# A change to a kernel

A Trainium2 kernel in Tile for eight cores. Each change is traced through the code before it is run; then its result is given, and at the end why.

## The inputs

From the reference program:

~~~python
D_MODEL = 1024
BATCH = 1
SEQ = 512
DEPTH = 1
HEAD_DIM = 64
N_HEADS_SB = 8
N_HEADS_FOX = 8
D_SB = N_HEADS_SB * HEAD_DIM
D_FOX = N_HEADS_FOX * HEAD_DIM
D_MIX = D_SB + D_FOX
D_IN = 3 * D_SB + 3 * D_FOX + N_HEADS_FOX
D_FF = 2816
D_PLE = 256
BLOCK_Q = 128
EPS = 1e-6
FFN_RES_WEIGHT = 0.5
FORGET_BIAS_INIT = 3.0
kernel_name = "hybrid_stickbreak_fox_macaron_block"
_drawn_inputs = setup_float32
def setup_float32(seed: int = 0) -> dict:
    key = jax.random.key(0)
    ks = iter(jax.random.split(key, 32))
    def dense(shape, fan_in):
        return jax.random.normal(next(ks), (DEPTH,) + shape, jnp.float32) * (fan_in ** -0.5)
    def gain(dim):
        return 1.0 + 0.02 * jax.random.normal(next(ks), (DEPTH, dim), jnp.float32)
    inp = {}
    inp["x"] = jax.random.normal(next(ks), (BATCH, SEQ, D_MODEL), jnp.float32)
    inp["p"] = jax.random.normal(next(ks), (DEPTH, BATCH, SEQ, D_PLE), jnp.float32)
    inp["ffn1_pre_g"] = gain(D_MODEL)
    inp["ffn1_w_gate"] = dense((D_MODEL, D_FF), D_MODEL)
    inp["ffn1_w_up"] = dense((D_MODEL, D_FF), D_MODEL)
    inp["ffn1_w_down"] = dense((D_FF, D_MODEL), D_FF)
    inp["ffn1_post_g"] = gain(D_MODEL)
    inp["mix_pre_g"] = gain(D_MODEL)
    inp["w_in"] = dense((D_MODEL, D_IN), D_MODEL)
    inp["b_forget"] = FORGET_BIAS_INIT + 0.5 * jax.random.normal(next(ks), (DEPTH, N_HEADS_FOX), jnp.float32)
    inp["sb_group_g"] = gain(D_SB)
    inp["fox_group_g"] = gain(D_FOX)
    inp["w_out"] = dense((D_MIX, D_MODEL), D_MIX)
    inp["mix_post_g"] = gain(D_MODEL)
    inp["ffn2_pre_g"] = gain(D_MODEL)
    inp["ffn2_w_gate"] = dense((D_MODEL, D_FF), D_MODEL)
    inp["ffn2_w_up"] = dense((D_MODEL, D_FF), D_MODEL)
    inp["ffn2_w_down"] = dense((D_FF, D_MODEL), D_FF)
    inp["ffn2_post_g"] = gain(D_MODEL)
    inp["ple_pre_g"] = gain(D_MODEL)
    inp["w_ple_gate"] = dense((D_MODEL, D_MODEL), D_MODEL)
    inp["w_ple_proj"] = dense((D_PLE, D_MODEL), D_PLE)
    inp["ple_post_g"] = gain(D_MODEL)
    return inp
def setup_float32(seed=0):
    import zlib
    import numpy as np
    out = dict(_drawn_inputs(seed))
    spreads = {}
    factors = {'ffn1_pre_g': 3.938,
     'ffn1_post_g': 5.565,
     'mix_pre_g': 3.333,
     'sb_group_g': 23.919,
     'fox_group_g': 24.442,
     'mix_post_g': 12.32,
     'ffn2_pre_g': 24.019,
     'ffn2_post_g': 37.685,
     'ple_pre_g': 33.9,
     'ple_post_g': 24.111}
    for name, (base, spread) in spreads.items():
        noise = np.random.default_rng([zlib.crc32(name.encode()), seed]).standard_normal(out[name].shape)
        drawn = base * np.exp(spread * noise) if base else spread * noise
        out[name] = __import__('jax').numpy.asarray(drawn.astype(out[name].dtype))
    for name, factor in factors.items():
        out[name] = (out[name] * factor).astype(out[name].dtype)
    return out
def setup_inputs():
    return {k: jnp.asarray(v).astype(jnp.bfloat16) for k, v in setup_float32(0).items()}
~~~

## The kernel

This version passes the check below. Parts that the changes do not touch are left out, as marked.

~~~python
import concourse.bass as bass
from concourse import mybir
from concourse.libnrt import PhysicalAddress, get_dma_mask_from_physical, logical_to_physical_core_id
AF = mybir.ActivationFunctionType
ALU = mybir.AluOpType
BF = mybir.dt.bfloat16
F16 = mybir.dt.float16
F32 = mybir.dt.float32
EPS = 1e-6
ACT_SCALE = 2.0 ** -6
NEG = -1.0e30
AGC = {1: ((0, 1), (1, 3), (3, 5), (5, 8)), 2: ((0, 1), (1, 4), (4, 8))}
RSC = ((0, 2), (2, 5), (5, 7), (7, 8))
LN_SET = "natural_log_exp_and_others"
def input_shard_spec():
    a = ("core_a", "core_b", "hbm")
    g = ("core_b", "hbm")
    spec = {
        "x": (None, "core_a", None),
        "p": (None, None, a, None),
        "b_forget": (None, a),
    }
    for n in ("ffn1", "ffn2"):
        spec[n + "_w_gate"] = (None, None, g)
        spec[n + "_w_up"] = (None, None, g)
        spec[n + "_w_down"] = (None, g, None)
    return spec
class Kernel:
    def __init__(self, tc, ins, outs, pool, pp):
        self.tc, self.nc, self.ins, self.out = tc, tc.nc, ins, outs[0]
        self.pool, self.pp = pool, pp
        self.n = 0
    def sb(self, shape, dt, name, tag=None):
        return self.pool.tile(shape, dt, name=name, tag=tag or name)
    def after(self, later, earlier):
        self.tc.add_manual_dep(
            later.ins,
            earlier.ins.name,
            mybir.DependencyInfo(mybir.DependencyClass.Sync, mybir.DependencyReason.DATA),
            reason="load order",
        )
    def mm(self, out, lhsT, rhs, start, stop, share=False):
        return self.nc.tensor.matmul(out, lhsT, rhs, start=start, stop=stop, skip_group_check=share)
    def buffers(self):
        sb = self.sb
        self.B = [self.pp.tile([128, 512], F32, name=f"bank{i}") for i in range(8)]
        self.rs = {}
        self.ag = {}
        for n in (1, 2):
            self.rs[n] = [sb([128, 4, b - a, 64], F16, f"rsin{n}_{a}") for a, b in RSC]
        self.ag[1] = [sb([128, b - a, 8, 64], F16, f"agin1_{a}") for a, b in AGC[1]]
        self.ag[2] = [sb([128, 4, b - a, 64], F16, f"agin2_{a}") for a, b in AGC[2]]
        self.oin = sb([128, 8, 64], F16, "oin")
        self.fin = [sb([128, 8, 256], BF, f"fin{i}") for i in range(2)]
    def shared(self):
        t = self.rs[1] + self.ag[1] + [self.oin] + self.ag[2] + self.rs[2] + self.fin
        return [x[:] for x in t]
    def consts(self):
        nc, sb = self.nc, self.sb
        g = nc.gpsimd
        self.identb = sb([128, 128], BF, "identb")
        self.ident = sb([128, 128], F16, "ident")
        self.onesb = sb([128, 128], BF, "onesb")
        self.blkb = sb([128, 128], BF, "blkb")
        self.eps = sb([128, 1], F32, "eps")
        self.epss = sb([128, 1], F32, "epss")
        self.un = sb([128, 128], F16, "un")
        self.negones = sb([128, 128], F16, "negones")
        self.masksb = sb([128, 128], BF, "masksb")
        self.maskfx = sb([128, 128], BF, "maskfx")
        self.tri = sb([128, 512], F16, "tri")
        self.one32 = sb([1, 1], F32, "one32")
        nc.vector.memset(self.one32[:], 1.0)
        v = nc.vector
        v.memset(self.eps[:], EPS)
        v.memset(self.epss[:], EPS * ACT_SCALE * ACT_SCALE)
        self.wrm = sb([128, 512], BF, "wrm")
        self.twosb = sb([128, 128], BF, "twosb")
        self.ones32 = sb([128, 128], F32, "ones32")
        v.memset(self.onesb[:], 1.0)
        v.memset(self.wrm[:], 0.0)
        v.memset(self.ident[:], 1.0)
        v.memset(self.twosb[:], 2.0)
        v.memset(self.ones32[:], 1.0)
        def sel(t, base, mult, step, op, fill, n=128):
            g.affine_select(out=t, in_=t, pattern=[[step, n]], compare_op=op, fill=fill, base=base, channel_multiplier=mult)
        sel(self.ident[:], 0, 1, -1, ALU.is_equal, 0.0)
        v.tensor_copy(self.identb[:], self.ident[:])
    def consts_late(self):
        nc = self.nc
        g, v = nc.gpsimd, nc.vector
        def sel(t, base, mult, step, op, fill, n=128):
            g.affine_select(out=t, in_=t, pattern=[[step, n]], compare_op=op, fill=fill, base=base, channel_multiplier=mult)
        g.memset(self.un[:], -1.0)
        sel(self.un[:], 0, 1, -1, ALU.is_ge, 0.0)
        g.memset(self.negones[:], -1.0)
        g.memset(self.masksb[:], 0.0)
        sel(self.masksb[:], 0, -1, 1, ALU.is_gt, NEG)
        g.memset(self.maskfx[:], 0.0)
        sel(self.maskfx[:], 0, 1, -1, ALU.is_ge, NEG)
        g.memset(self.tri[:], 1.0)
        sel(self.tri[:], 0, -1, 1, ALU.is_ge, 0.0, 512)
        g.memset(self.blkb[:], 0.0)
        g.memset(self.blkb[0:64, 0:64], 1.0)
        g.memset(self.blkb[64:128, 64:128], 1.0)
    def load_first(self):
        nc, sb, ins = self.nc, self.sb, self.ins
        x = ins["x"]
        self.x = [sb([128, 1024], BF, f"x{i}", f"early{i}") for i in range(2)]
        self.gpre = sb([8, 128], BF, "gpre")
        self.wg, self.wu, self.wd = {}, {}, {}
        for c in (slice(0, 512), slice(512, 1024)):
            nc.sync.dma_start(out=self.x[0][:, c], in_=x[0, 0:128, c])
        nc.sync.dma_start(out=self.x[1][:], in_=x[0, 128:256, :])
        nc.sync.dma_start(out=self.gpre[:], in_=ins["ffn1_pre_g"][0, :].rearrange("(k p) -> k p", p=128))
        self.alloc_ffn(1)
        for j in range(4):
            self.load_gu(1, j)
    def alloc_ffn(self, n):
        self.wg[n] = [self.sb([128, 2, 704], BF, f"wg{n}_{j}", f"wg{j}") for j in range(4)]
        self.wu[n] = [self.sb([128, 2, 704], BF, f"wu{n}_{j}", f"wu{j}") for j in range(4)]
        self.wd[n] = self.sb([128, 6, 1024], BF, f"wd{n}", "wd")
    def load_gu(self, n, j, gate=True, up=True):
        r = slice(j * 256, (j + 1) * 256)
        for name, w, on in (("gate", self.wg, gate), ("up", self.wu, up)):
            if on:
                src = self.ins[f"ffn{n}_w_{name}"][0, r, :].rearrange("(k p) f -> p k f", p=128)
                self.nc.sync.dma_start(out=w[n][j][:], in_=src)
    def load_down(self, n, gate=None):
        nc = self.nc
        w = self.ins[f"ffn{n}_w_down"]
        def tiles(k, m):
            return nc.sync.dma_start(out=self.wd[n][:, k:m, :], in_=w[0, k * 128:m * 128, :].rearrange("(k p) f -> p k f", p=128))
        d = tiles(0, 3)
        if gate is not None:
            self.after(d, gate)
        for h in range(2):
            nc.sync.dma_start(out=self.wd[n][h * 64:h * 64 + 64, 5, :], in_=w[0, 640:704, :])
        tiles(3, 5)
    def load_small(self):
        nc, sb, ins = self.nc, self.sb, self.ins
        names = ["ffn1_post_g", "mix_pre_g", "mix_post_g", "ffn2_pre_g", "ffn2_post_g", "ple_pre_g"]
        self.gv = sb([56, 128], BF, "gv")
        for i, n in enumerate(names):
            nc.gpsimd.dma_start(out=self.gv[i * 8:(i + 1) * 8, :], in_=ins[n][0, :].rearrange("(k p) -> k p", p=128))
        nc.gpsimd.dma_start(out=self.gv[48:56, 0:64], in_=ins["sb_group_g"][0, :].rearrange("(k p) -> k p", p=64))
        nc.gpsimd.dma_start(out=self.gv[48:56, 64:128], in_=ins["fox_group_g"][0, :].rearrange("(k p) -> k p", p=64))
        self.bfg = sb([128, 1], BF, "bfg")
        nc.gpsimd.dma_start(out=self.bfg[:], in_=ins["b_forget"][0:1, 0:1].to_broadcast([128, 1]))
    def load_own(self):
        nc, sb = self.nc, self.sb
        self.xo = sb([64, 1024], BF, "xo")
        self.pid = nc.sync.partition_id()
        nc.sync.dma_start(out=self.xo[:], in_=self.ins["x"][0, bass.ds((self.pid % 4) * 64, 64), :])
    def load_win(self, part, gate=None):
        nc, sb, ins = self.nc, self.sb, self.ins
        w = ins["w_in"]
        if part == 0:
            self.wq = sb([128, 8, 385], BF, "wq")
        for s, b in list(enumerate((0, 3, 1, 4, 2, 5)))[part * 4:part * 4 + 4]:
            d = nc.sync.dma_start(
                out=self.wq[:, :, s * 64:(s + 1) * 64],
                in_=w[0, :, bass.ds(self.pid * 64 + b * 512, 64)].rearrange("(k p) f -> p k f", p=128),
            )
            if gate is not None:
                self.after(d, gate)
                gate = None
        if part == 1:
            nc.sync.dma_start(out=self.wq[:, :, 384:385], in_=w[0, :, bass.ds(self.pid + 3072, 1)].rearrange("(k p) f -> p k f", p=128))
    def load_wout(self, gate):
        nc = self.nc
        self.wo = self.sb([128, 8, 1024], BF, "wo")
        w = self.ins["w_out"]
        for h in range(2):
            for s in range(0, 8, 4):
                r = slice(h * 512 + s * 64, h * 512 + (s + 4) * 64)
                d = nc.sync.dma_start(
                    out=self.wo[h * 64:(h + 1) * 64, s:s + 4, :], in_=w[0, r, :].rearrange("(s p) n -> p s n", p=64)
                )
                if h == 0 and s == 0:
                    self.after(d, gate)
    def load_ple(self):
        nc, sb, ins = self.nc, self.sb, self.ins
        self.wpp = sb([128, 2, 1024], BF, "wpp")
        nc.sync.dma_start(out=self.wpp[:], in_=ins["w_ple_proj"][0].rearrange("(k p) f -> p k f", p=128))
        self.gpo = sb([128, 512], BF, "gpo")
        for h in range(2):
            nc.sync.dma_start(
                out=self.gpo[h * 64:(h + 1) * 64, :],
                in_=ins["ple_post_g"][0:1, h * 512:(h + 1) * 512].to_broadcast([64, 512]),
            )
    def load_pleg(self, ks, gate=None):
        nc, sb, ins = self.nc, self.sb, self.ins
        for k in ks:
            t = sb([128, 1024], BF, f"wpg{k}", f"early{k}")
            self.wpg.append(t)
            d = nc.sync.dma_start(out=t[:], in_=ins["w_ple_gate"][0, k * 128:(k + 1) * 128, :])
            if gate is not None:
                self.after(d, gate)
                gate = None
    def rstd(self, out, ss, scale, eps):
        nc = self.nc
        self.n += 1
        t = self.sb([128, ss.shape[1]], F32, f"ln{self.n}")
        nc.scalar.activation(t[:], ss, AF.Ln, bias=eps[:, 0:1], scale=scale)
        nc.scalar.activation(out, t[:], AF.Exp, scale=-0.5)
        return t
    def warm(self, n, bank, cols=512):
        for _ in range(n):
            self.mm(self.B[bank][:, 0:cols], self.onesb[:], self.wrm[:, 0:cols], True, True)
    def prenorm_x(self):
        self.hT = self.sb([128, 8, 256], F16, "hT")
        self.gp = self.sb([128, 8], F32, "gp")
        self.rb = self.sb([128, 256], F32, "rb")
        self.xst = {}
    def stat_x(self, i):
        nc = self.nc
        a = self.sb([128, 1], F32, f"ssa{i}")
        b = self.sb([128, 1], F32, f"ssb{i}")
        j = self.sb([128, 1024], BF, f"junk{i}", f"junk{i % 2}")
        nc.scalar.activation(j[:, 0:512], self.x[i][:, 0:512], AF.Square, accum_out=a[:])
        nc.vector.tensor_tensor_reduce(
            out=j[:, 512:1024], in0=self.x[i][:, 512:1024], in1=self.x[i][:, 512:1024], scale=1.0 / 1024, scalar=EPS,
            op0=ALU.mult, op1=ALU.add, accum_out=b[:],
        )
        self.xst[i] = (a, b)
    def rstd_x(self, bank):
        nc = self.nc
        t = [self.sb([128, 1], F32, f"lnx{i}") for i in range(2)]
        r = [self.sb([128, 1], F32, f"rx{i}") for i in range(2)]
        dg = self.sb([128, 256], F32, "dgx")
        for i in range(2):
            a, b = self.xst[i]
            nc.scalar.activation(t[i][:], a[:], AF.Ln, bias=b[:, 0:1], scale=1.0 / 1024)
        for i in range(2):
            nc.scalar.activation(r[i][:], t[i][:], AF.Exp, scale=-0.5)
        for i in range(2):
            nc.vector.tensor_scalar_mul(dg[:, i * 128:i * 128 + 128], self.ident[:], r[i][:])
        self.dgx, self.rbank = dg, self.B[bank][:, 0:256]
    def spread_x(self):
        self.mm(self.rbank, self.ones32[:], self.dgx[:], True, True)
        self.nc.scalar.copy(self.rb[:], self.rbank)
    XB = (6, 7, 5, 4)
    def trans_x(self, i):
        for k in range(8):
            c = k % 2 * 256 + i * 128
            self.mm(self.B[self.XB[k // 2]][:, c:c + 128], self.x[i][:, k * 128:(k + 1) * 128], self.identb[:], True, True)
    def evac_x(self, k):
        nc, st, c = self.nc, self.B[self.XB[k // 2]], k % 2 * 256
        if k // 2 % 2 == 0:
            nc.scalar.activation(self.hT[:, k, :], st[:, c:c + 256], AF.Copy, scale=self.gp[:, k:k + 1])
        else:
            nc.vector.tensor_scalar_mul(self.hT[:, k, :], st[:, c:c + 256], self.gp[:, k:k + 1])
    def gu(self, n, ks, rhs, ms=range(6), parts=(0, 1)):
        w = (self.wg[n], self.wu[n])
        for k in ks:
            for m in ms:
                b, j, kk = self.B[m], k // 2, k % 2
                for i in parts:
                    if m < 5:
                        self.ffn = self.mm(
                            b[:, i * 256:i * 256 + 256], w[i][j][:, kk, m * 128:m * 128 + 128], rhs(k), k == 0 and i == 0, k == 7, share=True
                        )
                    else:
                        self.mm(b[i * 64:i * 64 + 64, 0:256], w[i][j][:, kk, 640:704], rhs(k), k == 0, k == 7, share=True)
    def silu(self, n, m):
        nc, b = self.nc, self.B[m]
        s = self.sb([128, 256], F16, f"silu{n}_{m}", f"silu{m}")
        p = slice(0, 128) if m < 5 else slice(64, 128)
        gate, up = (b[:, 0:256], b[:, 256:512]) if m < 5 else (b[0:64, 0:256], b[64:128, 0:256])
        if n == 1:
            gs = self.sb([128, 256], F16, f"gs{m}", f"gs{m % 2}")
            q = slice(0, gate.shape[0])
            nc.vector.tensor_mul(gs[q, :], gate, self.rb[q, :])
            gate = gs[q, :]
        nc.scalar.activation(s[p, :], gate, AF.Silu)
        if n == 1:
            z = self.sb([128, 256], F16, f"zs{m}", f"zs{m % 2}")
            (nc.vector if m == 4 else nc.gpsimd).tensor_mul(z[p, :], s[p, :], self.rb[p, :])
            s = z
        return lambda: self.glu(n, m, p, up, s)
    def glu(self, n, m, p, up, s):
        nc = self.nc
        nc.vector.scalar_tensor_tensor(out=self.act[n][m][p, :], in0=up, scalar=ACT_SCALE, in1=s[p, :], op0=ALU.mult, op1=ALU.mult)
        if m == 5:
            nc.vector.tensor_copy(self.act[n][m][0:64, :], self.act[n][m][64:128, :])
    DB = (6, 7, 5, 0, 1, 2, 3, 4)
    def down(self, n, cc, sem0, mid, head):
        nc, B = self.nc, self.B
        nd, nm = head
        def step(d, ms):
            for m in ms:
                p = slice(0, 128) if m < 5 else slice(64, 128) if d % 2 else slice(0, 64)
                self.mm(
                    B[self.DB[d]][:, 0:256], self.wd[n][p, m, d * 128:(d + 1) * 128], self.act[n][m][p, :], m == (0 if d < nd else 5), m == 4
                )
        for d in range(nd):
            step(d, range(nm))
        for d in range(8):
            step(d, range(5, 6))
        sd, c, jobs = None, 0, []
        for d in range(8):
            step(d, range(nm if d < nd else 0, 5))
            a, b = RSC[c]
            if d == a:
                sd = self.sb([128, 4, b - a, 64], F16, f"rsout{n}_{c}", f"rsout{c}")
            src, dst = B[self.DB[d]][:, 0:256].rearrange("p (s t) -> p s t", s=4), sd[:, :, d - a, :]
            if d % 2 == 1:
                self.sent = nc.scalar.copy(dst, src)
            else:
                nc.vector.tensor_copy(dst, src)
            if d == b - 1:
                jobs.append((self.rs[n][c], lambda q, t=sd: t[:, q], cc.sems[sem0 + c]))
                c += 1
                if c == 1:
                    self.exchange(cc, jobs)
                    jobs = []
            if d == 4:
                mid()
        self.exchange(cc, jobs)
    def exchange(self, cc, jobs):
        for arm in self.tc.SwitchCoreId([mybir.EngineType.Pool], n=512):
            rank = arm.logical % 8
            base, me = arm.logical - rank % 4, rank % 4
            phys = [logical_to_physical_core_id(base + q, arm.node_id_4, trn_type="TRN2") for q in range(4)]
# ... lines 326 to 328 left out
            for tile, src, sem in jobs:
# ... lines 330 to 332 left out
                if every[me]:
                    cc.remote_dma_fused([bass.RemoteDMATransfer(dma_engine_mask=every[me], pieces=t)])
                else:
                    for q in range(4):
                        cc.remote_dma_fused([bass.RemoteDMATransfer(dma_engine_mask=mask[me][q], pieces=t[q:q + 1])])
            for tile, src, sem in jobs:
                cc.wait_inc(sem, sum(bin(every[q] or mask[q][me]).count("1") for q in range(4)), acquire=[tile[:]])
    def chain_begin(self, tag, sf, st, gpost, gpp, gsq, xy):
        sb = self.sb
        ch = dict(
            tag=tag, sf=sf, st=st, gpost=gpost, gpp=gpp, gsq=gsq, xy=xy,
            u=sb([128, 8, 64], F16, f"u{tag}"),
            sq=sb([128, 8, 64], BF, f"sq{tag}"),
            xu=sb([128, 8, 64], BF, f"xu{tag}"),
        )
        if gpp is not None:
            ch["ug"] = sb([128, 8, 64], F16, f"ug{tag}")
        return ch
    def scaled(self, out, f, g, k0, k1):
        n = k1 - k0
        k = slice(k0, k1)
        self.nc.vector.tensor_mul(out[:, k, :], f.rearrange("p (k t) -> p k t", k=n), g[:, k].unsqueeze(2).to_broadcast([128, n, 64]))
    def scaled_act(self, out, bank, g, k0, k1):
        for k in range(k0, k1):
            o = (k - k0) * 64
            self.nc.scalar.activation(out[:, k, :], bank[:, o:o + 64], AF.Copy, scale=g[:, k:k + 1])
    def chain_chunk(self, ch, f, k0, k1, late=False):
        nc = self.nc
        k = slice(k0, k1)
        fk = f.rearrange("p (k t) -> p k t", k=k1 - k0)
        if not late:
            nc.scalar.activation(ch["sq"][:, k, :], fk, AF.Square)
        if ch["gpp"] is None:
            self.scaled(ch["u"], f, ch["gpost"], k0, k1)
        nc.vector.tensor_mul(ch["xu"][:, k, :], fk, ch["xy"][:, k, :])
        if ch["gpp"] is not None:
            self.scaled(ch["ug"], f, ch["gpp"], k0, k1)
        if late:
            return lambda: nc.scalar.activation(ch["sq"][:, k, :], fk, AF.Square)
    def sums_f(self, ch, k0, k1):
        for kk in range(k0, k1):
            self.mm(ch["sf"][:, 0:64], self.onesb[:], ch["sq"][:, kk, :], kk == 0, kk == 7)
    def sums_s(self, ch, k0, k1):
        st = ch["st"]
        for kk in range(k0, k1):
            self.mm(st[:, 64:128], ch["gsq"][:, kk:kk + 1].to_broadcast([128, 128]), ch["sq"][:, kk, :], kk == 0, kk == 7, share=True)
        for kk in range(k0, k1):
            self.mm(st[:, 128:192], self.twosb[:], ch["xu"][:, kk, :], False, kk == 7, share=True)
    def chain_end(self, ch, eps, xg, s0, send, early=None):
        nc, sb, tag, st = self.nc, self.sb, ch["tag"], ch["st"]
        v = nc.vector
# ... lines 384 to 386 left out
        nc.scalar.activation(rr[:], ln[:], AF.Exp, scale=-1.0)
        if early is not None:
            early()
        q = [sb([128, 64], F32, f"q{tag}{i}") for i in range(4)]
        w = sb([128, 8, 64], F16, f"w{tag}")
        def wr(a, b):
            v.tensor_mul(w[:, a:b, :], ch["ug"][:, a:b, :], r[:].unsqueeze(1).to_broadcast([128, b - a, 64]))
        pieces = AGC[int(tag[1] != "1") + 1]
        m = pieces[-1][0]
        def add(a, b):
            v.tensor_add(w[:, a:b, :], w[:, a:b, :], xg[:, a:b, :])
# ... lines 398 to 408 left out
        for i, (a, b) in enumerate(pieces):
# ... lines 410 to 412 left out
            send(i, h[:, a:b, :])
        return r, q[3]
    def chain_x(self, ch, r, x):
        nc, sb, tag = self.nc, self.sb, ch["tag"]
        v = nc.vector
        t = sb([128, 8, 64], F16, f"t{tag}")
        xn = sb([128, 8, 64], F32, f"x{tag}")
        v.tensor_mul(t[:], ch["u"][:], r[:].unsqueeze(1).to_broadcast([128, 8, 64]))
        v.tensor_add(xn[:], t[:], x[:])
        return xn
    def times(self, name, x, g, scale=1.0):
        t = self.sb([128, 8, 64], F16, name)
        self.nc.vector.scalar_tensor_tensor(
            out=t[:], in0=x[:], scalar=scale, in1=g.unsqueeze(2).to_broadcast([128, 8, 64]), op0=ALU.mult, op1=ALU.mult
        )
        return t
    def scale_pleg(self, g, ks):
        self.wpgs = [t[:].bitcast(F16) for t in self.wpg]
        for k in ks:
            self.nc.vector.tensor_scalar_mul(self.wpgs[k], self.wpg[k][:], g[:, k:k + 1])
    def gate_mm(self, out, src, ks):
        for k in ks:
            for h in range(2):
                self.mm(
                    out[h * 64:(h + 1) * 64, :], src[:, k, :], self.wpgs[k][:, h * 512:(h + 1) * 512], k == 0, k == 7, share=True
                )
    def back(self, src, dst):
        for k in range(8):
            h = k // 4
            self.mm(dst[h * 64:(h + 1) * 64, (k % 4) * 128:(k % 4 + 1) * 128], src[:, k, :], self.ident[:], True, True)
    def reduce_rs(self, n, c, bank):
        a, b = RSC[c]
        w = (b - a) * 64
        for R in range(4):
            i = self.mm(self.B[bank][:, 0:w], self.ident[:], self.rs[n][c][:, R, :, :], R == 0, R == 3)
            if R == 0:
                self.reduced = i
        return self.B[bank][:, 0:w]
    def gather(self, cc, i, src, sem):
        k = cc.remote_dma_broadcast_einops(self.ag[1][i][:], src, remote_sem=cc.sems[sem], repeat="R p k t -> S p k R t")
        cc.wait_inc(cc.sems[sem], k, acquire=[self.ag[1][i][:]])
    def hk(self, n, k):
        for i, (a, b) in enumerate(AGC[n]):
            if a <= k < b:
                if n == 2:
                    return self.ag[2][i][:, :, k - a, :]
                return self.ag[n][i][:, k - a, :, :].rearrange("p r t -> p (r t)")
    def qkv(self, scale):
        nc, B, sb = self.nc, self.B, self.sb
        def qk(k):
            h = self.hk(1, k)
            self.mm(B[0][:], self.wq[:, k, 0:128], h, k == 0, k == 7)
            self.mm(B[1][:], self.wq[:, k, 128:256], h, k == 0, k == 7)
        def vf(k):
            h = self.hk(1, k)
            for i in range(4):
                bank, o = B[2 + i // 2], (i % 2) * 129
                first = k == 0 and i % 2 == 0
                self.mm(bank[:, o:o + 129], h[:, i * 128:(i + 1) * 128], self.wq[:, k, 256:385], first, k == 7, share=True)
# ... lines 472 to 487 left out
        def zqk(j):
            self.mm(z[j], k[0:64, j * 128:(j + 1) * 128], q[0:64, j * 128:512], j != 3, False, share=True)
        def lqk(i):
            self.mm(L[i], q[64:128, i * 128:(i + 1) * 128], k[64:128, 0:(i + 1) * 128], i != 0, False, share=True)
        def lmask(i):
            self.mm(L[i][:, i * 128:(i + 1) * 128], self.identb[:], self.maskfx[:], False, True, share=True)
        def zmask(j):
            self.mm(z[j][:, 0:128], self.identb[:], self.masksb[:], False, False, share=True)
# ... lines 496 to 525 left out
    def attention(self, gate):
        nc, B, sb = self.nc, self.B, self.sb
# ... lines 528 to 530 left out
        for j in (3, 2, 1, 0):
            for jj in range(3, j, -1):
                self.mm(z[j][:, (jj - j) * 128:], self.negones[:], sp[jj][:], False, False, share=True)
            self.mm(z[j], self.un[:], sp[j][:], False, True, share=True)
        nl, nm, P, ssum = [None] * 4, [None] * 4, [None] * 4, [None] * 4
        for i in (3, 2, 1, 0):
            w = (i + 1) * 128
# ... lines 538 to 541 left out
            )
        dg = {}
        a = [sb([128, 512 - j * 128], F16, f"a{j}") for j in range(4)]
        def aexp(j):
            nc.scalar.activation(a[j][:], z[j], AF.Exp)
# ... lines 547 to 553 left out
        T = [B[0][:, 0:128], *L[1:]]
        osb, ofx = (B[1][0:64, 0:256], B[5][0:64, 0:256]), (B[6][64:128, 0:256], B[7][64:128, 0:256])
        so = sb([128, 8, 64], F16, "so")
        PT = sb([128, 4, 512], F16, "PT")
        def norm(i):
            rc = sb([128, 1], F32, f"rc{i}")
            dg[i] = sb([128, 128], F16, f"dg{i}")
            nc.vector.reciprocal(rc[:], ssum[i][:])
            nc.vector.tensor_scalar_mul(dg[i][:], self.ident[:], rc[:])
            for j in range(i + 1):
                self.mm(T[i][:, j * 128:(j + 1) * 128], P[i][:, j * 128:(j + 1) * 128], dg[i][:], True, True)
        def back(i, eng):
            src = T[i].rearrange("p (j c) -> p j c", c=128)
            dst = PT[:, 0:i + 1, i * 128:(i + 1) * 128]
            if eng is nc.scalar:
                nc.scalar.copy(dst, src)
            else:
                nc.vector.tensor_copy(dst, src)
        def pv(i):
            for j in range(i + 1):
                self.mm(ofx[i // 2][:, i % 2 * 128:i % 2 * 128 + 128], v[:, j, 64:128], PT[:, j, i * 128:(i + 1) * 128], j == 0, j == i)
        gate(range(0, 4))
        norm(3)
        gate(range(4, 5))
        norm(2)
        back(3, nc.vector)
        gate(range(5, 6))
        norm(1)
        pv(3)
        back(2, nc.vector)
        def av(j, n):
            lo = max(j * 128, n * 256)
            self.mm(osb[n][:, lo - n * 256:256], v[:, j, 0:64], a[j][:, lo - j * 128:(n + 1) * 256 - j * 128], j == n * 2 + 1, j == 0, share=True)
        av(3, 1)
        av(2, 1)
# ... lines 589 to 597 left out
        for n in (1, 0):
            nc.scalar.copy(so[0:64, n * 4:n * 4 + 4].rearrange("p s t -> p (s t)"), osb[n])
        pv(1)
        pv(0)
        self.sent = nc.vector.tensor_copy(so[64:128, 0:4].rearrange("p s t -> p (s t)"), ofx[0])
        gate(range(6, 8))
        self.warm(5, 0)
        return so
    def group_norm(self):
        nc, B, sb = self.nc, self.B, self.sb
# ... lines 608 to 618 left out
        for h in range(2):
            k = slice(h * 4, h * 4 + 4)
            nc.vector.tensor_mul(mg[:, k, :], w[:, k, :], r[:].unsqueeze(1).to_broadcast([128, 4, 64]))
        self.mg = mg
    def mix_out(self, c, bank):
        m = self.B[bank][:, 0:128]
        for dd in range(2):
            d = c * 2 + dd
            for s in range(8):
                self.mm(
                    m[:, dd * 64:dd * 64 + 64], self.wo[:, s, d * 128:(d + 1) * 128], self.mg[:, s, :],
                    s == 0 and dd == 0, s == 7, share=True,
                )
        return m
    def run(self, cc):
        nc, B, sb = self.nc, self.B, self.sb
        A, V = nc.scalar, nc.vector
        self.act = {n: [sb([128, 256], F16, f"act{n}_{m}", f"act{m}") for m in range(6)] for n in (1, 2)}
        self.load_first()
        nc.scalar.preload_act_table_set(LN_SET)
        self.consts()
        self.load_small()
        self.prenorm_x()
        self.load_own()
        self.load_down(1)
        self.load_win(0)
        self.wpg = []
        self.warm(3, 0)
        self.warm(1, 0, 256)
        self.trans_x(0)
        self.stat_x(0)
        self.warm(1, 0, 384)
        self.mm(B[1][:, 0:8], self.gpre[:], self.identb[0:8, 0:8], True, True)
        V.tensor_copy(self.gp[:], B[1][:, 0:8])
        self.trans_x(1)
        self.warm(1, 0, 256)
        for k in (0, 2, 1, 3, 4, 6, 5, 7):
            self.evac_x(k)
        self.stat_x(1)
        self.rstd_x(6)
        nc.scalar.preload_act_table(AF.Silu)
        self.consts_late()
        def h1(k):
            return self.hT[:, k, :]
        for ks, ms, part in (
            ((0, 1), range(5), 0), ((0, 1), range(5), 1), ((2, 3), range(5), 0), ((2, 3), range(5), 1), (range(4), (5,), None),
            ((4, 5), range(5), 0), ((4, 5), range(5), 1), (range(4, 8), (5,), None),
        ):
            self.gu(1, ks, h1, ms, (0, 1) if part is None else (part,))
            if part is None and 0 in ks:
                self.spread_x()
        glu = self.silu(1, 5)
        gt = sb([128, 56], F32, "gt")
        xT = sb([128, 8, 64], BF, "xT")
        xsq = sb([128, 8, 64], BF, "xsq")
        s0 = sb([128, 64], F32, "s0")
        xp = B[6][:].rearrange("p (k t) -> p k t", k=8)
        for m in range(5):
            self.gu(1, (6, 7), h1, (m,))
            last, glu = glu, self.silu(1, m)
            last()
            if m == 0:
                self.mm(B[7][:, 0:56], self.gv[:], self.identb[0:56, 0:56], True, True)
                for k in range(8):
                    self.mm(xp[:, k, :], self.xo[:, k * 128:(k + 1) * 128], self.identb[0:64, 0:64], k == 0, k == 7, share=True)
            if m == 1:
                A.copy(gt[:], B[7][:, 0:56])
                A.copy(xT[:], xp)
            if m == 2:
                A.activation(xsq[:], xT[:], AF.Square)
        glu()
        for k in range(8):
            self.mm(B[7][:, 64:128], self.onesb[:], xsq[:, k, :], k == 0, k == 7)
        A.copy(s0[:], B[7][:, 64:128])
        self.gg = gt[:, 48:56]
        g1post, gmpre, gmpost, g2pre, g2post, gppre = (gt[:, i * 8:(i + 1) * 8] for i in range(6))
        for t in (g1post, g2post):
            V.tensor_scalar_mul(t, t, 0.5)
        gpp = [sb([128, 8], F32, f"gpp{i}") for i in range(3)]
        for t, a, b, f in zip(gpp, (g1post, gmpost, g2post), (gmpre, g2pre, gppre), (1.0, 1.0, 0.5)):
            V.scalar_tensor_tensor(out=t[:], in0=a, scalar=f, in1=b, op0=ALU.mult, op1=ALU.mult)
        gph = sb([128, 8], F32, "gph")
        V.tensor_scalar_mul(gph[:], gppre, 0.5)
        gs = sb([128, 56], BF, "gs")
        V.tensor_mul(gs[:], gt[:], gt[:])
        self.negb = sb([128, 1], F32, "negb")
        V.tensor_scalar_mul(self.negb[:], self.bfg[:], -1.0)
        xy = sb([128, 8, 64], F16, "xy0")
        nc.gpsimd.tensor_mul(xy[:], xT[:], g1post.unsqueeze(2).to_broadcast([128, 8, 64]))
        xg = sb([128, 8, 64], F16, "xg0")
        nc.gpsimd.tensor_mul(xg[:], xT[:], gmpre.unsqueeze(2).to_broadcast([128, 8, 64]))
        nc.scalar.preload_act_table_set(LN_SET)
        redb = (6, 0, 1, 7)
        ch = self.chain_begin("f1", B[2], B[3], g1post, gpp[0], gs[:, 0:8], xy)
        def piece(n, c, ch=ch, redb=redb, late=False):
            return self.chain_chunk(ch, self.reduce_rs(n, c, redb[c]), *RSC[c], late=late)
        self.down(1, cc, 0, lambda: piece(1, 0), (4, 3))
        self.load_win(1, self.sent)
        self.load_pleg(range(2))
        for c in range(1, 4):
            piece(1, c)
            if c == 1:
                self.sums_f(ch, 0, 5)
                self.sums_s(ch, *RSC[0])
        self.sums_f(ch, 5, 8)
        self.sums_s(ch, 2, 8)
        self.warm(11, 4)
        r, s0 = self.chain_end(ch, self.epss, xg, s0, lambda i, h: self.gather(cc, i, h, 4 + i))
        for c in range(4):
            self.scaled(ch["u"], B[redb[c]][:, 0:(RSC[c][1] - RSC[c][0]) * 64], g1post, *RSC[c])
        gate = nc.scalar.preload_act_table(AF.Softplus)
        x1 = self.chain_x(ch, r, xT)
        x16 = sb([128, 8, 64], F16, "x16")
        nc.scalar.copy(x16[:], x1[:])
        xg = self.times("xg1", x1, g2pre)
        xy = self.times("xy1", x1, gmpost)
        self.load_pleg(range(2, 8), gate)
        self.scale_pleg(gph, range(2))
        self.qkv(lambda: self.scale_pleg(gph, range(2, 8)))
        self.alloc_ffn(2)
        self.load_wout(gate)
        self.load_gu(2, 0)
        so = self.attention(lambda ks: self.gate_mm(B[3], x16, ks))
        k = cc.remote_dma_broadcast_einops(self.oin[:], so[:], remote_sem=cc.sems[8], rearrange="R p S t -> S p R t")
        cc.wait_inc(cc.sems[8], k, acquire=[self.oin[:]])
        self.prow = sb([64, 256], BF, "prow")
        self.after(nc.sync.dma_start(out=self.prow[:], in_=self.ins["p"][0, 0, :, :]), self.sent)
# ... lines 746 to 749 left out
        self.group_norm()
        A.copy(pas[:], B[3][:])
        self.back(x16, B[1])
        A.copy(x2T[:], B[1][:])
        ch = self.chain_begin("m2", B[0], B[1], gmpost, gpp[1], gs[:, 16:24], xy)
        mb = (4, 5, 2, 3)
        for c in range(4):
# ... lines 757 to 763 left out
        r, s2 = self.chain_end(
            ch, self.eps, xg, s0, lambda i, h: jobs.append((self.ag[2][i], lambda q, h=h: h, cc.sems[9 + i])),
            lambda: [self.scaled_act(ch["u"], B[mb[c]], gmpost, c * 2, c * 2 + 2) for c in (2, 3)],
        )
        self.exchange(cc, jobs)
        pT = sb([128, 2, 64], BF, "pT")
        for j in range(2):
            self.mm(B[7][:, j * 64:j * 64 + 64], self.prow[:, j * 128:(j + 1) * 128], self.identb[0:64, 0:64], True, True)
        A.mul(pT[:], B[7][:, 0:128].rearrange("p (j t) -> p j t", j=2), 0.5)
        self.gate_mm(B[6], ch["u"], range(6))
        for h in range(2):
            self.mm(B[2][h * 64:(h + 1) * 64, 0:1], r[0:1, :], self.ident[0:1, 0:1], True, True, share=True)
            self.mm(B[2][h * 64:(h + 1) * 64, 1:2], s2[0:1, :], self.one32[0:1, 0:1], False, True, share=True)
        rs2 = sb([128, 2], F32, "rs2T")
        self.back(ch["u"], B[7])
        self.gate_mm(B[6], ch["u"], range(6, 8))
        A.copy(rs2[:], B[2][:, 0:2])
        nc.scalar.preload_act_table(AF.Silu)
        x2 = self.chain_x(ch, r, x1)
        xy = self.times("xy2", x2, g2post)
        V.scalar_tensor_tensor(out=pas[:], in0=B[6][:], scalar=rs2[:, 0:1], in1=pas[:], op0=ALU.mult, op1=ALU.add)
        V.scalar_tensor_tensor(out=x2T[:], in0=B[7][:], scalar=rs2[:, 0:1], in1=x2T[:], op0=ALU.mult, op1=ALU.add)
        s2T = sb([128, 1], F32, "s2T")
        V.tensor_scalar(out=s2T[:], in0=rs2[:, 1:2], scalar1=1.0 / 1024, scalar2=EPS, op0=ALU.mult, op1=ALU.add)
        def h2(k):
            return self.hk(2, k)
        self.gu(2, (0, 1), h2, range(5))
        self.load_down(2, self.ffn)
        self.load_ple()
        self.gu(2, (2, 3), h2, range(5))
        self.gu(2, range(8), h2, (5,))
        self.silu(2, 5)()
        for m in range(5):
            self.gu(2, (4, 5, 6, 7), h2, (m,))
            self.silu(2, m)()
        nc.scalar.preload_act_table_set("exp_and_others")
        ch = self.chain_begin("f3", None, None, g2post, None, None, xy)
        redb2 = (6, 0, 4, 2)
        self.down(2, cc, 12, lambda: piece(2, 0, ch, redb2), (2, 4))
        pb, ut, st, s1p, ppg = B[3], B[5], B[1], B[7], B[6]
        st2 = sb([128, 8, 2], BF, "st2")
        V.memset(st2[:], 1.0 / 1024)
        V.tensor_scalar_mul(st2[:, :, 1], gs[:, 32:40], 1.0 / 1024)
        two = sb([128, 1], BF, "two")
        V.memset(two[:], 2.0 / 1024)
        mhalf = sb([128, 1], F32, "mhalf")
        V.memset(mhalf[:], -0.5)
        def rpow(out, ms):
            nc.gpsimd.tensor_tensor(out=out, in0=ms, in1=mhalf[:], op=ALU.pow)
        def sums(a, b):
            for k in range(a, b):
                for h in range(2):
                    o = st[h * 64:(h + 1) * 64]
                    self.mm(o[:, 0:2], ch["sq"][:, k, :], st2[:, k, :], k == 0, k == 7, share=True)
            for k in range(a, b):
                for h in range(2):
                    o = s1p[h * 64:(h + 1) * 64]
                    self.mm(o[:, 0:1], ch["xu"][:, k, :], two[:], k == 0, k == 7, share=True)
        piece(2, 1, ch, redb2)
        sums(0, 2)
        self.gate_mm(pb, ch["u"], range(0, 2))
        sq = piece(2, 2, ch, redb2, late=True)
        piece(2, 3, ch, redb2)
        sq()
# ... lines 828 to 832 left out
        for j in range(2):
            for h in range(2):
                self.mm(
                    ppg[h * 64:(h + 1) * 64, :], pT[:, j, :], self.wpp[:, j, h * 512:(h + 1) * 512], j == 0, j == 1, share=True
                )
        sc = sb([128, 3], F32, "scp")
        V.tensor_scalar_add(sc[:, 0:1], st[:, 0:1], EPS * ACT_SCALE * ACT_SCALE)
        V.tensor_copy(sc[:, 1:2], st[:, 1:2])
        V.tensor_copy(sc[:, 2:3], s1p[:, 0:1])
        r = sb([128, 1], F32, "rf3")
        rpow(r[:], sc[:, 0:1])
        q = [sb([128, 1], F32, f"qp{i}") for i in range(2)]
        V.scalar_tensor_tensor(out=q[0][:], in0=sc[:, 1:2], scalar=r[:], in1=sc[:, 2:3], op0=ALU.mult, op1=ALU.add)
        V.scalar_tensor_tensor(out=q[1][:], in0=q[0][:], scalar=r[:], in1=s2T[:], op0=ALU.mult, op1=ALU.add)
        r3 = sb([128, 1], F32, "r3p")
        rpow(r3[:], q[1][:])
# ... lines 849 to 851 left out
        H = [slice(h * 256, h * 256 + 256) for h in range(2)]
# ... lines 853 to 858 left out
        def x3_half(c):
            V.scalar_tensor_tensor(out=x3[:, c], in0=ut[:, c], scalar=r[:], in1=x2T[:, c], op0=ALU.mult, op1=ALU.add)
# ... lines 861 to 885 left out
    def collect(self, cc, fo, H):
        nc, tc = self.nc, self.tc
        T = mybir.EngineType
# ... lines 889 to 905 left out
def kernel(tc, ins, outs):
    with tc.sbuf_pool(name="sb", bufs=1) as pool, tc.psum_pool(name="ps", bufs=1) as pp:
        k = Kernel(tc, ins, outs, pool, pp)
        k.buffers()
        with tc.manual_schedule():
            with tc.collective(replica_groups=[list(range(8))], shared_outs=k.shared(), sems=20) as cc:
                k.run(cc)
~~~

## The check

Each version is built for the chip and then run in the instruction-level simulator with its race detector on. The run must end, and the outputs must be finite and agree with the reference within bounds. A version can fail by a data race, a semaphore race, a deadlock, NaN or inf, wrong values, a read of memory that it has not written, or a refusal by the build. The simulator fills memory that was never written with NaN and refuses most reads of bytes that still belong to an earlier tile. Tile gives a tile its slot at its first write; tiles of one tag take their slots in the order in which the code first writes them, while other ready work may be reordered; a deadlock over slots is found when the kernel is built.

## Change 1, to the kernel above

~~~diff
--- before.py
+++ after.py
@@ -76,12 +76,10 @@
         v.memset(self.epss[:], EPS * ACT_SCALE * ACT_SCALE)
         self.wrm = sb([128, 512], BF, "wrm")
         self.twosb = sb([128, 128], BF, "twosb")
-        self.ones32 = sb([128, 128], F32, "ones32")
         v.memset(self.onesb[:], 1.0)
         v.memset(self.wrm[:], 0.0)
         v.memset(self.ident[:], 1.0)
         v.memset(self.twosb[:], 2.0)
-        v.memset(self.ones32[:], 1.0)
         def sel(t, base, mult, step, op, fill, n=128):
             g.affine_select(out=t, in_=t, pattern=[[step, n]], compare_op=op, fill=fill, base=base, channel_multiplier=mult)
         sel(self.ident[:], 0, 1, -1, ALU.is_equal, 0.0)
@@ -211,7 +209,8 @@
     def prenorm_x(self):
         self.hT = self.sb([128, 8, 256], F16, "hT")
         self.gp = self.sb([128, 8], F32, "gp")
-        self.rb = self.sb([128, 256], F32, "rb")
+        self.rb = self.sb([128, 2, 256], F32, "rb")
+        self.rb5 = self.sb([128, 256], F32, "rb5")
         self.xst = {}
     def stat_x(self, i):
         nc = self.nc
@@ -228,7 +227,7 @@
         nc = self.nc
         t = [self.sb([128, 1], F32, f"lnx{i}") for i in range(2)]
         r = [self.sb([128, 1], F32, f"rx{i}") for i in range(2)]
-        dg = self.sb([128, 256], F32, "dgx")
+        dg = self.sb([128, 256], F16, "dgx")
         for i in range(2):
             a, b = self.xst[i]
             nc.scalar.activation(t[i][:], a[:], AF.Ln, bias=b[:, 0:1], scale=1.0 / 1024)
@@ -238,8 +237,12 @@
             nc.vector.tensor_scalar_mul(dg[:, i * 128:i * 128 + 128], self.ident[:], r[i][:])
         self.dgx, self.rbank = dg, self.B[bank][:, 0:256]
     def spread_x(self):
-        self.mm(self.rbank, self.ones32[:], self.dgx[:], True, True)
-        self.nc.scalar.copy(self.rb[:], self.rbank)
+        act, c = self.nc.scalar, ACT_SCALE
+        self.mm(self.rbank, self.onesb[:], self.dgx[:], True, True)
+        act.copy(self.rb[:, 0, :], self.rbank)
+        act.mul(self.rb[:, 1, :], self.rbank, c)
+        act.copy(self.rb5[0:64, :], self.rbank[0:64, :])
+        act.mul(self.rb5[64:128, :], self.rbank[64:128, :], c)
     XB = (6, 7, 5, 4)
     def trans_x(self, i):
         for k in range(8):
@@ -267,23 +270,25 @@
         nc, b = self.nc, self.B[m]
         s = self.sb([128, 256], F16, f"silu{n}_{m}", f"silu{m}")
         p = slice(0, 128) if m < 5 else slice(64, 128)
+        if n == 1:
+            t = self.sb([128, 512], F16, f"gu{m}", f"gu{(0, 1, 2, 0, 1, 3)[m]}")
+            if m < 5:
+                nc.vector.tensor_mul(t[:], b[:], self.rb[:].rearrange("p h t -> p (h t)"))
+                b = t
+            else:
+                nc.vector.tensor_mul(t[:, 0:256], b[:, 0:256], self.rb5[:])
+                b = t
         gate, up = (b[:, 0:256], b[:, 256:512]) if m < 5 else (b[0:64, 0:256], b[64:128, 0:256])
-        if n == 1:
-            gs = self.sb([128, 256], F16, f"gs{m}", f"gs{m % 2}")
-            q = slice(0, gate.shape[0])
-            nc.vector.tensor_mul(gs[q, :], gate, self.rb[q, :])
-            gate = gs[q, :]
         nc.scalar.activation(s[p, :], gate, AF.Silu)
-        if n == 1:
-            z = self.sb([128, 256], F16, f"zs{m}", f"zs{m % 2}")
-            (nc.vector if m == 4 else nc.gpsimd).tensor_mul(z[p, :], s[p, :], self.rb[p, :])
-            s = z
-        return lambda: self.glu(n, m, p, up, s)
-    def glu(self, n, m, p, up, s):
-        nc = self.nc
-        nc.vector.scalar_tensor_tensor(out=self.act[n][m][p, :], in0=up, scalar=ACT_SCALE, in1=s[p, :], op0=ALU.mult, op1=ALU.mult)
-        if m == 5:
-            nc.vector.tensor_copy(self.act[n][m][0:64, :], self.act[n][m][64:128, :])
+        def glu():
+            a = self.act[n][m]
+            if n == 1:
+                nc.vector.tensor_mul(a[p, :], up, s[p, :])
+            else:
+                nc.vector.scalar_tensor_tensor(out=a[p, :], in0=up, scalar=ACT_SCALE, in1=s[p, :], op0=ALU.mult, op1=ALU.mult)
+            if m == 5:
+                nc.vector.tensor_copy(a[0:64, :], a[64:128, :])
+        return glu
     DB = (6, 7, 5, 0, 1, 2, 3, 4)
     def down(self, n, cc, sem0, mid, head):
         nc, B = self.nc, self.B
@@ -660,31 +665,34 @@
         self.consts_late()
         def h1(k):
             return self.hT[:, k, :]
-        for ks, ms, part in (
-            ((0, 1), range(5), 0), ((0, 1), range(5), 1), ((2, 3), range(5), 0), ((2, 3), range(5), 1), (range(4), (5,), None),
-            ((4, 5), range(5), 0), ((4, 5), range(5), 1), (range(4, 8), (5,), None),
-        ):
-            self.gu(1, ks, h1, ms, (0, 1) if part is None else (part,))
-            if part is None and 0 in ks:
-                self.spread_x()
-        glu = self.silu(1, 5)
+        for ks, ms in (((0, 1), range(4)), ((0, 1), (4,)), ((2, 3), range(5))):
+            for part in range(2):
+                self.gu(1, ks, h1, ms, (part,))
+        self.spread_x()
+        self.gu(1, range(4), h1, (5,))
+        for part in range(2):
+            self.gu(1, (4, 5), h1, range(3), (part,))
+        self.gu(1, (6, 7), h1, range(3), (0,))
         gt = sb([128, 56], F32, "gt")
         xT = sb([128, 8, 64], BF, "xT")
         xsq = sb([128, 8, 64], BF, "xsq")
         s0 = sb([128, 64], F32, "s0")
         xp = B[6][:].rearrange("p (k t) -> p k t", k=8)
-        for m in range(5):
-            self.gu(1, (6, 7), h1, (m,))
+        glu = None
+        for m in (0, 1, 2, 5, 3, 4):
+            if m < 3:
+                self.gu(1, (6, 7), h1, (m,), (1,))
+            else:
+                self.gu(1, range(4, 8), h1, (m,))
             last, glu = glu, self.silu(1, m)
-            last()
-            if m == 0:
+            if last is not None:
+                last()
+            if m == 5:
                 self.mm(B[7][:, 0:56], self.gv[:], self.identb[0:56, 0:56], True, True)
                 for k in range(8):
                     self.mm(xp[:, k, :], self.xo[:, k * 128:(k + 1) * 128], self.identb[0:64, 0:64], k == 0, k == 7, share=True)
-            if m == 1:
                 A.copy(gt[:], B[7][:, 0:56])
                 A.copy(xT[:], xp)
-            if m == 2:
                 A.activation(xsq[:], xT[:], AF.Square)
         glu()
         for k in range(8):
~~~

### Trace

1. Hunks in order.
 a. `consts`: `ones32` (512 B per partition) and its memset go.
 b. `prenorm_x`: `rb` becomes [128, 2, 256] F32; `rb5` [128, 256] F32 is new.
 c. `rstd_x`: `dgx` goes from F32 to F16.
 d. `spread_x`: the matmul takes `onesb` (BF) as stationary operand; four ScalarE writes fill `rb` and `rb5` from bank 6.
 e. `silu`/`glu`: one VectorE multiply moves the bank to a F16 tile with tags gu0 to gu3; the tags gs0/1 and zs0/1 go; `glu` becomes a closure.
 f. `run`: a new order of the gate/up matmuls over banks 0 to 5, and the `gt`, `xT`, `xsq` work moves to the m == 5 trip.

2. Hunk a. Is `ones32` still read? The printed lines read it only in the old `spread_x`, now replaced. Some lines are left out (in attention, chain_end, collect, exchange, group_norm, qkv and parts of `run`); they are not guessed at. VectorE loses one memset with no waits on it except the old matmul.

3. Hunks c and d, operand legality. `self.mm(self.rbank, self.onesb[:], self.dgx[:], True, True)` mixes BF and F16. `gu` multiplies `w[i][j]` (BF) by `hT` (F16), and this pairing runs in the passing kernel, so a 16-bit mix is accepted by this builder. `onesb` is memset to 1.0 in `consts`, well before. `dgx` is fully written: columns 0:128 and 128:256 by two `tensor_scalar_mul` of `ident` (diagonal) by `r[i]`. Each output column sums 128 products of which one is non-zero, so `rbank[p, t]` is r of token t rounded to F16, relative error at most 2^-11. x is normal with unit spread, so r is near 1: no overflow, and the loss is below bf16's.

4. Coverage of `rb` and `rb5`. `rb[:, 0, :]` gets r, `rb[:, 1, :]` gets r × 2^-6; `rb5[0:64]` gets r and `rb5[64:128]` gets r × 2^-6. All bytes are written, by ScalarE from PSUM, with starts at partitions 0 and 64 in both source and target. `act.mul` with a float occurs already as `A.mul(pT[:], ..., 0.5)`. Copies run after `preload_act_table(AF.Silu)`; the Trainium skill's ScalarE page says copy and identity sit in every table set, so the loaded table does not matter.

5. Bank 6 around `spread_x`. Earlier contents: transposes for k = 0, 1, evacuated by `evac_x(0)` and `evac_x(1)`, traced before. Then the matmul, four ScalarE reads, and later `xp` matmuls into bank 6 at the m == 5 trip. Tile sees read-then-write on that bank and orders it. `xp` starts with k == 0 `start`, clearing the bits of the whole bank; k = 1..7 then overwrite disjoint columns. Nothing of `rbank` is needed by then, since all four readers precede it in the trace.

6. Do the accumulation bits survive the new order? Bank 0: the first write is k = 0, i = 0, start True (k == 0 and i == 0), clearing the bank's bits. Next k = 1 i = 0 adds to columns 0:256. Then part 1, k = 0: start False, columns 256:512 have clear bits, overwrite; k = 1 adds. No further start hits bank 0 to 3. Bank 4: `((0, 1), (4,))`, part 0 then part 1, same pattern. Its former contents are the transposes for k = 6, 7, read by `evac_x(6)`, `evac_x(7)` on VectorE; the write waits on them.

7. Bank 5: `self.gu(1, range(4), h1, (5,))` with parts (0, 1). k = 0, i = 0 starts on partitions 0:64 (quadrants 0, 1), i = 1 starts on 64:128 (quadrants 2, 3). Per the PSUM page, groups in different quadrants are independent, so the second start leaves the first intact. Later `range(4, 8)` never starts.

8. Is every k counted once for each m and part?
 m = 0, 1, 2: (0,1) both, (2,3) both, (4,5) both through `range(3)`, (6,7) part 0 ahead of the loop, part 1 inside the loop. Complete.
 m = 3: (0,1), (2,3), then `range(4, 8)` both parts in the loop. Complete.
 m = 4: (0,1) separately, (2,3) in `range(5)`, then 4..7. Complete.
 m = 5: 0..3 and 4..7. Complete.
 Part 0's stop at k = 7 now precedes part 1's k = 6 in banks 0 to 2. Stop has no effect on the bits, the columns differ, and these calls pass `share=True`, which skips the group check.

9. Hunk e, the multiply for m < 5: `tensor_mul(t[:], b[:], rb as [128, 512])`. One PSUM input, one SBUF input, SBUF output: legal. Columns 0:256 (gate) meet r, columns 256:512 (up) meet r × 2^-6, matching the slices `b[:, 0:256], b[:, 256:512]` taken after `b = t`. `up` × r × 2^-6 is about 4/64 in size, comfortable in F16. The product up·silu equals the former up × 2^-6 × (silu × r). So the scale appears once for n = 1, and the n = 2 branch keeps `ACT_SCALE`.

10. For m == 5: t[:, 0:256] = bank × `rb5`; gate = t[0:64], up = t[64:128]. Silu writes `s[64:128]` from partition 0, the same shift as the old `gs[0:64]` to `s[64:128]`. Then `a[64:128] = up * s[64:128]`: both SBUF inputs start in quadrant 2, so the quadrant hang condition is not met. The columns 256:512 of this tile stay unwritten and nobody slices them.

11. Slots with bufs = 1. Do the tags deadlock? The trips: silu 0 (gu0); silu 1 (gu1), glu 0; silu 2 (gu2), glu 1; silu 5 (gu3), glu 2; silu 3 (gu0 again), glu 5; silu 4 (gu1 again), glu 3; then glu 4. gu0 is rewritten by silu 3 after glu 0, its last reader, has been traced two trips before; gu1 likewise after glu 1. A glu lag of one never meets a reuse distance of three or more. No cycle; all dependencies point backwards in issue order.

12. First trip: `glu = None`, `last = None`, guarded by `if last is not None`. Last: `glu()` after the loop runs glu 4, so act 0..5 are all written before `down(1, ...)`, whose head wants m = 0, 1, 2 and m = 5.

13. Moved block at m == 5: bank 7 columns 0:56 from `gv` (loaded by `load_small`), `gt`, `xT`, `xsq` written once there; `s0` sums read `xsq` after the loop, and `g1post` etc. read `gt` later. Bank 7's transposes (k = 2, 3) were evacuated on VectorE. The removed GpSimd multiplies carried only data waits, gone with their tiles.

14. Space: +1 KiB `rb`, +1 KiB `rb5`, +4 KiB gu, −0.5 `ones32`, −0.5 `dgx`, −2 KiB gs and zs: +3 KiB. The whole total cannot be formed with the left-out tiles; the large weights alone add to about 80 KiB of about 208 KiB.

15. Weighing. No printed line gives a fault. The riskiest new access is the reuse of gu0 and gu1 by trips 3 and 4, closed by `last()` running glu 0 and glu 1 earlier; next the part-split accumulation, closed by `k == 0 and i == 0`. The remaining doubt is a left-out use of `ones32` or a rounding bound. The forecast is a pass.

Verdict before the run: it passes the check (chance of passing: 90 in 100).

### Result

The version passed the check.

## Why change 1 passed

A near version deadlocked:

~~~text
concourse.bass_interp.DeadlockException: Deadlock detected!
Tile gu5_393 (needed by I-394, InstTensorTensor from kernel.py::279) is waiting for a slot of tag 'gu2' of pool 'sb' (bufs=1); all of that tag's slots are held by gu2_380.
If the tiles on a line above must be live at the same time, raise bufs= for their tag or give some of them another tag.
Core 0, ins I-395, InstActivation from kernel.py::282 deadlocked waiting for instruction I-394, InstTensorTensor from kernel.py::279 to complete in instruction I-395
Core 0, ins I-396, InstTensorTensor from kernel.py::286 deadlocked waiting for instruction I-394, InstTensorTensor from kernel.py::279 to start in instruction I-396
[cut]
~~~

From that version to this one:

~~~diff
--- before.py
+++ after.py
@@ -272,5 +272,5 @@
         p = slice(0, 128) if m < 5 else slice(64, 128)
         if n == 1:
-            t = self.sb([128, 512], F16, f"gu{m}", f"gu{m % 3}")
+            t = self.sb([128, 512], F16, f"gu{m}", f"gu{(0, 1, 2, 0, 1, 3)[m]}")
             if m < 5:
                 nc.vector.tensor_mul(t[:], b[:], self.rb[:].rearrange("p h t -> p (h t)"))
~~~

The tightest spot is the tag of the product tile in `silu`, with `bufs=1`. The loop `for m in (0, 1, 2, 5, 3, 4)` traces `self.silu(1, m)` before `last()`, so a tile is still to be read by its own `glu` when the next trip's tile is first written.

Hence a tag must not recur on the very next trip. That rule follows from the code, whose `with tc.manual_schedule():` makes VectorE issue its instructions in the order written, together with the stated slot rule: a tile takes its slot at its first write, and one slot serves the tag.

The table `(0, 1, 2, 0, 1, 3)[m]` differs from `m % 3` only at m = 5: 3 instead of 2. m = 5 runs directly after m = 2. Under `m % 3` both used `gu2`, and the message says so: `gu5_393` waits for a slot of `gu2`, held by `gu2_380`.

The multiply into the new tile is I-394. I-396, on line 286 the multiply in `glu`, follows the Silu of m = 5 (I-395), so it is the `glu` of m = 2 that would free the slot; it stands behind I-394 on VectorE and waits for I-394 to start. That closes the cycle.

With `gu3` the m = 5 tile has its own slot. `gu0` and `gu1` recur four trips later, after their readers. Tile finds such a cycle while building, so the near version gives no program.

The trace in hindsight. The forecast was right. Step 11 decided it: it set the `glu` lag of one against the reuse distance and listed m = 5 under `gu3`.

One count there is false: "has been traced two trips before". In the order 0, 1, 2, 5, 3, 4, glu 0 is traced on the second trip and silu 3 on the fifth, so it is three trips; the same holds for glu 1 and silu 4.

Step 15 named the `gu0`/`gu1` reuse as riskiest. The near version shows the tighter place was m = 5 directly behind m = 2.

The result settles the doubts of step 15 for the simulator: a left-out use of `ones32`, and the rounding bound. Step 2 rested partly on left-out lines. On a chip: not run.

To carry over. When a loop's order changes and each tile is read one trip late, list the tags in the new execution order, not by index: with `bufs=1` no tag may recur on the next trip if the new tile's first write is issued ahead of the old tile's last read on the same engine.
